# A change to a kernel

A Trainium2 kernel in raw Bass for eight cores. Each change is traced through the code before it is run; then its result is given, and at the end why.

## The inputs

From the reference program:

~~~python
D_MODEL = 2048
BATCH = 2
SEQ = 4096
DEPTH = 1
DEC_BATCH = 8
DEC_SEQ = 64
PAST_LEN = 4096
N_HEADS = 8
HEAD_DIM = 128
ATTN_W = N_HEADS * HEAD_DIM
CONV_CH = D_MODEL - ATTN_W
CONV_WIDTH = 3
IN_COLS = 3 * ATTN_W + 3 * CONV_CH
D_FF = ((8 * D_MODEL + 3 * 256 - 1) // (3 * 256)) * 256
QBLOCK = 128
EPS = 1e-6
def setup_inputs(seed: int = 0) -> dict:
    key = jax.random.key(seed)
    ks = jax.random.split(key, 20)
    f32 = jnp.float32
    nrm = lambda k, shape, s: jax.random.normal(k, shape, f32) * s
    return {
        "x_prompt": nrm(ks[0], (BATCH, SEQ, D_MODEL), 1.0),
        "x_sample": nrm(ks[1], (DEC_BATCH, DEC_SEQ, D_MODEL), 1.0),
        "cache_k": nrm(ks[2], (DEPTH, DEC_BATCH, PAST_LEN, N_HEADS, HEAD_DIM), 1.0),
        "cache_v": nrm(ks[3], (DEPTH, DEC_BATCH, PAST_LEN, N_HEADS, HEAD_DIM), 1.0),
        "state_conv": nrm(ks[4], (DEPTH, DEC_BATCH, CONV_WIDTH - 1, CONV_CH), 1.0),
        "g_norm1": 1.0 + nrm(ks[5], (DEPTH, D_MODEL), 0.01),
        "w_in": nrm(ks[6], (DEPTH, D_MODEL, IN_COLS), D_MODEL ** -0.5),
        "g_q": 1.0 + nrm(ks[7], (DEPTH, HEAD_DIM), 0.01),
        "g_k": 1.0 + nrm(ks[8], (DEPTH, HEAD_DIM), 0.01),
        "conv_w": nrm(ks[9], (DEPTH, CONV_WIDTH, CONV_CH), CONV_WIDTH ** -0.5),
        "g_attn_out": 1.0 + nrm(ks[10], (DEPTH, ATTN_W), 0.01),
        "g_conv_out": 1.0 + nrm(ks[11], (DEPTH, CONV_CH), 0.01),
        "w_out": nrm(ks[12], (DEPTH, D_MODEL, D_MODEL), D_MODEL ** -0.5),
        "g_norm2": 1.0 + nrm(ks[13], (DEPTH, D_MODEL), 0.01),
        "w_gate": nrm(ks[14], (DEPTH, D_MODEL, D_FF), D_MODEL ** -0.5),
        "w_up": nrm(ks[15], (DEPTH, D_MODEL, D_FF), D_MODEL ** -0.5),
        "w_down": nrm(ks[16], (DEPTH, D_FF, D_MODEL), D_FF ** -0.5),
    }
~~~

## The kernel

This version passes the check below. Parts that the changes do not touch are left out, as marked.

~~~python
import contextlib
import numpy as np
import ml_dtypes
import concourse.bass as bass
import concourse.mybir as mybir
from concourse.bass_utils import run_bass_kernel_spmd
F32 = mybir.dt.float32
BF = mybir.dt.bfloat16
AF = mybir.ActivationFunctionType
ALU = mybir.AluOpType
EPS = 1e-6
NEG = -30000.0
D = 2048
DFF = 5632
NOWN = 1088
# ... lines 16 to 18 left out
        self.eng, self.sem, self.n = eng, sem, 0
# ... lines 20 to 25 left out
def build():
# ... lines 27 to 38 left out
    din("gaT", [128, 8]); din("gcT", [128, 8]); din("cwT", [128, 24]); din("scT", [128, 16])
# ... lines 40 to 45 left out
    with contextlib.ExitStack() as es:
        uid = [0]
        def sem(name, stack=None):
            uid[0] += 1
            return (stack or es).enter_context(nc.semaphore(f"{name}_{uid[0]}"))
        def sb(name, shape, dt, stack=None):
            uid[0] += 1
            return (stack or es).enter_context(nc.sbuf_tensor(f"{name}_{uid[0]}", list(shape), dt))
# ... lines 54 to 58 left out
        gaT = sb("gaTs", [128, 8], F32); gcT = sb("gcTs", [128, 8], F32)
# ... lines 60 to 67 left out
        consts = (("ident", identb), ("negT", negTb), ("negU", negUb), ("maskp", maskpb), ("masks", masksb),
                  ("onesb", onesb), ("gaT", gaT), ("gcT", gcT), ("cwT", cwT), ("scT", scT),
                  ("gqbc", gqs), ("gkbc", gkb))
        with nc.Block() as blk:
# ... lines 72 to 77 left out
            def _(dve):
                dve.wait_ge(s_c, 16 * len(consts))
                dve.tensor_scalar(out=gqs[:], in0=gqs[:], scalar1=float(128.0 ** -0.5), scalar2=None, op0=ALU.mult)
        mblocks = [(m, 128) for m in range(8)] + [(8, 64)]
        tiles = [(0, 512), (512, 512), (1024, 64)]
        with contextlib.ExitStack() as esM:
            mixA = sb("mixA", [128, 8, NOWN], BF, esM)
            mixC = sb("mixC", [128, 8, NOWN], BF, esM)
            with contextlib.ExitStack() as esQ:
# ... lines 87 to 89 left out
                stage_a(nc, d, sb, ps, sem, tr, w_in_v, mixA, mixC, qT, knew, vnew, gqs, gkb)
                stage_mix(nc, d, sb, ps, sem, tr, w_in_v, qT, knew, vnew, identb, negTb, negUb, maskpb, masksb, onesb, gaT,
                          mixA, ssq_a, mixC, cwT, scT, gcT, ssq_c)
            with contextlib.ExitStack() as esC:
                x1 = sb("x1", [128, 9, D], F32, esC)
                stage_out(nc, d, sb, ps, sem, mblocks, mixA, mixC, x1, ssq_a, ssq_c, lna, lnc, ra, rc)
# ... lines 96 to 99 left out
def stage_a(nc, d, sb, ps, sem, tr, w_in_v, spare0, spare1, qT, knew, vnew, gqs, gkb):
    with contextlib.ExitStack() as es:
# ... lines 102 to 139 left out
        s_g = sem("g1"); s_w = [sem(f"w{i}") for i in range(6)]
# ... lines 141 to 169 left out
        with nc.Block() as blk:
# ... lines 171 to 215 left out
            def _(pool):
                for i, c0 in enumerate((1024, 1536, 2048, 2560, 0, 512)):
                    for half in range(2):
                        pool.dma_start(out=w[i][:, half * 8:(half + 1) * 8, :],
                                       in_=w_in_v[:, half * 8:(half + 1) * 8, c0:c0 + 512]).then_inc(s_w[i], 16)
# ... lines 221 to 232 left out
            def _(act):
                ch = Chain(act, s_as)
                def front(bi):
# ... lines 236 to 240 left out
                    ch.step(act.activation(out=hn[i2][:R, :], in_=xb[i2][:R, :], func=AF.Square, accum_out=ss[i2][:R, :]))
# ... lines 242 to 245 left out
                def head_rstd(bi, kind, o):
# ... lines 247 to 250 left out
                    for h in range(4):
                        ch.step(act.activation(out=junk[:R, h * 128:(h + 1) * 128], in_=pKV[use % 4][:R, h * 128:(h + 1) * 128],
                                               func=AF.Square, accum_out=ssk[i2][:R, o + h:o + h + 1]))
# ... lines 254 to 305 left out
            def _(dve):
                n_rk = [0]
                def norm_x(bi):
# ... lines 309 to 311 left out
                    dve.scalar_tensor_tensor(out=hn[i2][:R, :], in0=xb[i2][:R, :], scalar=rs[i2][:R, :], in1=g1b[:R, :],
                                             op0=ALU.mult, op1=ALU.mult).then_inc(s_hn, 1)
# ... lines 314 to 322 left out
                def norm_half(bi, kind, o, dst, hf, r0, r1, g):
                    i2 = bi % 2
                    use = use_of[bi, kind]
                    for h in range(4):
                        c = hf * 512 + h * 128
                        ins = dve.scalar_tensor_tensor(out=dst[r0:r1, c:c + 128], in0=pKV[use % 4][r0:r1, h * 128:(h + 1) * 128],
                                                       scalar=rk[i2][r0:r1, o + h:o + h + 1], in1=g[r0:r1, :],
                                                       op0=ALU.mult, op1=ALU.mult)
# ... lines 331 to 361 left out
            def _(pe):
# ... lines 363 to 371 left out
                def project(bi, kind, wi, lhs):
                    R = rows(bi)
                    use = use_of[bi, kind]
                    if bi == 0 or kind[0] == "q" and q_of[bi] == 0:
                        pe.wait_ge(s_w[wi], 32)
# ... lines 377 to 387 left out
                    project(bi, "k1", 1, lambda kc: hnT[i2][:, kc, :R])
                    if bi + 1 < NB:
                        transpose_x(bi + 1)
                    project(bi, "v0", 2, lambda kc: hnT[i2][:, kc, :R])
                    project(bi, "v1", 3, lambda kc: hnT[i2][:, kc, :R])
                    if bi == SMP:
                        project(bi, "q0", 4, lambda kc: hnT[i2][:, kc, :R])
                        project(bi, "q1", 5, lambda kc: hnT[i2][:, kc, :R])
                    elif queries(bi):
                        hb = hblk[(bi // 4) % 2]
                        pe.wait_ge(s_hb, hb_of[bi])
                        project(bi, "q0", 4, lambda kc: hb[:, kc, 2:130])
                        project(bi, "q1", 5, lambda kc: hb[:, kc, 2:130])
                    pe.wait_ge(s_kn, kn_of[bi, "k1"])
                    if bi >= 1:
                        pe.wait_ge(s_kT, bi)
                    for h in range(8):
                        ins = tr(pe, pKT[:, h, :R], kbf[i2][:R, h * 128:(h + 1) * 128])
                    ins.then_inc(s_trk, 1)
                    if queries(bi):
                        pe.wait_ge(s_kn, kn_of[bi, "q1"])
                        if q_of[bi] >= 1:
                            pe.wait_ge(s_qT, q_of[bi])
                        for h in range(8):
                            ins = tr(pe, pQT[:, h, :R], qbf[:R, h * 128:(h + 1) * 128])
                        ins.then_inc(s_trq, 1)
def stage_mix(nc, d, sb, ps, sem, tr, w_in_v, qT, knew, vnew, identb, negTb, negUb, maskpb, masksb, onesb, gaT,
              mixA, ssq_a, mixC, cwT, scT, gcT, ssq_c):
    with contextlib.ExitStack() as es:
        kTh = [sb(f"kTh{i}", [128, 4096], BF, es) for i in range(2)]
        Vh = [sb(f"Vh{i}", [128, 16, 256], BF, es) for i in range(2)]
        kst = [sb(f"kstc{i}", [128, 2, 1024], BF, es) for i in range(2)]
        hTo = sb("hTo", [128, 16, NCV], BF, es)
        flat = hTo[:, :, :].rearrange("p k t -> p (k t)")
        vst = [flat[:, i * 2048:(i + 1) * 2048].rearrange("p (m n) -> p m n", m=2) for i in range(5)]
        kTs = [flat[:, (5 + i) * 2048:(6 + i) * 2048].rearrange("p (a b) -> p a b", b=128) for i in range(2)]
        wc = [sb(f"wc{i}", [128, 3, 16, 128], BF, es) for i in range(2)]
        c32 = sb("c32", [128, 390], F32, es)
        u32 = [sb(f"u32{i}", [128, 390], F32, es) for i in range(2)]
        t1 = sb("t1", [128, 384], F32, es)
        oc32 = [sb(f"oc32{i}", [128, 384], F32, es) for i in range(2)]
        osqc = sb("osqc", [128, 384], F32, es)
        cacc = sb("cacc", [128, NOWN], F32, es)
        cpT = sb("cpT", [128, 16], F32, es); csT = sb("csT", [128, 16], F32, es)
        ef = [sb(f"ef{i}", [128, 3, 512], BF, es) for i in range(4)]
        tt = [sb(f"tt{i}", [128, 512], BF, es) for i in range(2)]
        lg = [sb(f"lg{i}", [128, 512], BF, es) for i in range(2)]
        rr = [sb(f"rr{i}", [128, 512], BF, es) for i in range(2)]
        wt = [sb(f"wt{i}", [128, 2, 512], BF, es) for i in range(3)]
        o32 = [sb(f"o32{i}", [128, 512], F32, es) for i in range(2)]
        osq = sb("osq", [128, 512], F32, es)
        oacc = sb("oacc", [128, NOWN], F32, es)
        pS = [ps(f"pS{i}", [128, 2, 512], F32, es) for i in range(2)]
        pR = ps("pR", [128, 512], F32, es)
        pO = ps("pO", [128, 512], F32, es)
        pX = [ps(f"pX{i}", [128, 512], F32, es) for i in range(2)]
        pC = [t[:, :].bitcast(BF).rearrange("p (a b) -> p a b", b=128) for t in pX]
        units, seqs = [], []
        for h in range(8):
            for s in range(2):
                top = 8 * s + 7
                for P in range(top, -1, -1):
                    c0 = max(0, P // 2 - 4 * s) * 128
                    units.append(dict(seq=len(seqs), first=P == top, last=P == 0, c0=c0, P=P, h=h, s=s,
                                      mask=P // 2 >= 4 * s and P % 2 == 1))
                seqs.append((h, s))
        first_smp = len(units)
        for P in range(16, -1, -1):
            units.append(dict(seq=len(seqs), first=P == 16, last=P == 0, c0=0, P=P, h=None, s=2, mask=False))
        seqs.append((None, 2))
        NU, NS = len(units), len(seqs)
        last_of = {u['seq']: ui for ui, u in enumerate(units) if u['last']}
        def c_of(P):
            return 15 - P
        tiles = [(0, 390), (390, 390), (780, 324)]
        work = [(g, ti) for g in range(8) for ti in range(3)]
        order = (1, 2, 0)
        fill, n = [0] * (NU + 3), 0
        for it in range(first_smp - 6):
            if it >= 18:
                fill[it] = min({0: 8, 128: 7, 256: 6, 384: 4}[units[it]['c0']], 1152 - n)
            if it == first_smp - 7:
                fill[it] = 1152 - n
            n += fill[it]
        done, n = [], 0
        for it in range(first_smp):
            n += fill[it]
            while len(done) < n // 16:
                done.append(it)
        at_u = [done[3 * c + 1] + 1 for c in range(24)]
        at_o = [max(at_u[c] + 3, done[3 * c + 2] + 1) for c in range(24)]
        s_kvl = [[sem("kva0"), sem("kva1")], [sem("kvb0"), sem("kvb1")]]
        s_ck = [sem("ck0"), sem("ck1")]; s_cv = [sem(f"cv{i}") for i in range(5)]
        s_C = sem("C"); s_kTs = [sem("kTsA"), sem("kTsD")]
        s_S = sem("S"); s_E = sem("E"); s_f = sem("f"); s_T = sem("T"); s_L = sem("L"); s_tri = sem("tri"); s_R = sem("R")
        s_w = sem("w"); s_O = sem("O"); s_oc = sem("oc"); s_mx = sem("mx"); s_sq = sem("sq"); s_sum = sem("sum")
        s_hi = sem("hi"); s_M = sem("M"); s_ps = sem("ps")
        s_h = [sem(f"hl{i}") for i in range(3)]; s_wc = [sem("wc0"), sem("wc1")]; s_G = sem("G"); s_c = sem("c32")
        s_u = sem("u"); s_co = sem("co"); s_csq = sem("csq"); s_csum = sem("csum"); s_cs = sem("cs")
        s_out = sem("cvo"); s_ds = sem("dsc")
        release = []
        for c in range(24):
            release += [(s_c, c + 1), (s_u, c + 1), (s_co, c + 1)]
        with nc.Block() as blk:
            @blk.sync
            def _(sp):
                for h in range(8):
                    b = h % 2
                    if h >= 2:
                        sp.wait_ge(s_O, last_of[2 * (h - 2) + 1] + 1)
                    for hf in range(2):
                        sp.dma_start(out=kTh[b][:, hf * 2048:(hf + 1) * 2048],
                                     in_=d["k_keep"][h, :, hf * 2048:(hf + 1) * 2048]).then_inc(s_kvl[hf][b], 16)
                        sp.dma_start(out=Vh[b][:, hf * 8:(hf + 1) * 8, :],
                                     in_=d["v_keep"][h, :, hf * 8:(hf + 1) * 8, :]).then_inc(s_kvl[hf][b], 16)
                    if h == 0:
                        for ti, (T0, n) in enumerate(tiles):
                            sp.dma_start(out=hTo[:, :, T0:T0 + n], in_=d["h_keep"][:, :, T0:T0 + n]).then_inc(s_h[ti], 16)
                sp.wait_ge(s_cs, 16)
                sp.dma_start(out=d["conv_pT"][:, :], in_=cpT[:, :]).then_inc(s_out, 16)
                sp.dma_start(out=d["conv_sT"][:, :], in_=csT[:, :]).then_inc(s_out, 16)
                sp.wait_ge(s_out, 32)
            @blk.gpsimd
            def _(pool):
                ckv = d["ck"].rearrange("(P p m) n -> P p m n", p=128, m=2)
                cvv = d["cv"].rearrange("(P p m) n -> P p m n", p=128, m=2)
                def load_keys(c):
                    if c >= 2:
                        pool.wait_ge(s_C, c - 1)
                    pool.dma_start(out=kst[c % 2][:, :, :], in_=ckv[15 - c]).then_inc(s_ck[c % 2], 16)
                def load_values(c):
                    if c >= 5:
                        pool.wait_ge(s_O, first_smp + c - 3)
                    else:
                        pool.wait_ge(s_G, 72)
                    pool.dma_start(out=vst[c % 5][:, :, :], in_=cvv[15 - c]).then_inc(s_cv[c % 5], 16)
                def load_w(g):
                    if g >= 2:
                        pool.wait_ge(s_G, 9 * (g - 1))
                    for j in order:
                        c0 = 3072 + 1024 * j + g * 128
                        pool.dma_start(out=wc[g % 2][:, j, :, :], in_=w_in_v[:, :, c0:c0 + 128]).then_inc(s_wc[g % 2], 16)
                def conv_out(c):
# ... lines 531 to 545 stand in the diff
                        pool.tensor_copy(out=acc, in_=osqc[:, :n]).then_inc(s_csum, 1)
                    else:
# ... lines 548 to 566 stand in the diff
                        if h == 0:
                            pool.tensor_copy(out=acc, in_=osq[:, :]).then_inc(s_sum, 1)
                        else:
                            pool.tensor_tensor(out=acc, in0=acc, in1=osq[:, :], op=ALU.add).then_inc(s_sum, 1)
                    else:
                        pool.tensor_tensor(out=osq[:, 0:256], in0=osq[:, 0:256], in1=osq[:, 256:512], op=ALU.add).then_inc(s_ps, 1)
                        pool.wait_ge(s_ps, 1)
                        pool.tensor_tensor(out=osq[:, 0:128], in0=osq[:, 0:128], in1=osq[:, 128:256], op=ALU.add).then_inc(s_ps, 1)
                        pool.wait_ge(s_ps, 2)
                        pool.tensor_tensor(out=oacc[:, 1024:1088], in0=osq[:, 0:64], in1=osq[:, 64:128], op=ALU.add).then_inc(s_sum, 1)
                load_w(0)
                load_w(1)
                for it in range(NU + 3):
                    for c in range(24):
                        if at_o[c] + 1 == it:
                            conv_out(c)
                    for g in range(2, 8):
                        if done[9 * (g - 1) - 1] + 1 == it:
                            load_w(g)
                    if it == first_smp - 24:
                        load_keys(0)
                        load_keys(1)
                    if it == first_smp:
                        for c in range(5):
                            load_values(c)
                    if first_smp < it <= first_smp + 16:
                        c = it - first_smp - 1
                        if 2 <= c + 2 < 16:
# ... lines 595 to 601 stand in the diff
                def cache_keys(P):
                    c = c_of(P)
                    pe.wait_ge(s_ck[c % 2], 16 * (c // 2 + 1))
                    if c == 0:
                        pe.wait_ge(s_co, 24)
                    if c >= 1:
                        pe.wait_ge(s_kTs[0], c)
                        pe.wait_ge(s_kTs[1], c)
                    for h in range(8):
                        for m in range(2):
                            ins = tr(pe, pC[h // 4][:, 2 * (h % 4) + m, :], kst[c % 2][:, m, h * 128:(h + 1) * 128])
                    ins.then_inc(s_C, 1)
                def scores(ui):
                    u = units[ui]; b = ui % 2; c0 = u['c0']; h = u['h']; P = u['P']
                    if ui >= 2:
                        pe.wait_ge(s_E, ui - 1)
                    if h is not None:
                        if u['first']:
                            pe.wait_ge(s_kvl[u['s']][h % 2], 32 * (h // 2 + 1))
                        for m in range(2):
                            ins = pe.matmul(pS[b][:, m, c0:512], lhsT=kTh[h % 2][:, P * 256 + m * 128:P * 256 + (m + 1) * 128],
                                            rhs=qT[:, h, u['s'] * 512 + c0:(u['s'] + 1) * 512], start=True, stop=not u['mask'])
                            if u['mask']:
                                ins = pe.matmul(pS[b][:, m, c0:c0 + 128], lhsT=identb[:, :], rhs=maskpb[:, m * 128:(m + 1) * 128],
                                                start=False, stop=True)
                    elif P == 16:
                        for hh in range(8):
                            pe.matmul(pS[b][:, 0, hh * 64:(hh + 1) * 64], lhsT=knew[:, hh, :], rhs=qT[:, hh, 1024:1088],
                                      start=hh == 0, stop=False)
                        pe.matmul(pS[b][:, 0, :], lhsT=identb[:, :], rhs=masksb[:, 0:512], start=False, stop=True)
                        ins = pe.matmul(pS[b][:, 1, :], lhsT=identb[:, :], rhs=masksb[:, 512:1024], start=True, stop=True)
                    else:
                        c = c_of(P)
                        pe.wait_ge(s_kTs[0], c + 1)
                        pe.wait_ge(s_kTs[1], c + 1)
                        for m in range(2):
                            for hh in range(8):
                                ins = pe.matmul(pS[b][:, m, hh * 64:(hh + 1) * 64], lhsT=kTs[c % 2][:, 2 * hh + m, :],
                                                rhs=qT[:, hh, 1024:1088], start=hh == 0, stop=hh == 7)
                    ins.then_inc(s_S, 1)
                def triangle(ui):
                    u = units[ui]; c0 = u['c0']
                    pe.wait_ge(s_L, ui + 1)
                    if u['first'] and ui >= 1:
                        pe.wait_ge(s_R, ui)
                    pe.matmul(pR[:, c0:512], lhsT=negTb[:, :], rhs=lg[ui % 2][:, c0:512], start=u['first'], stop=True, skip_group_check=True
                              ).then_inc(s_tri, 1)
                def rest(ui):
                    u = units[ui]; c0 = u['c0']
                    if not u['last']:
                        pe.wait_ge(s_R, ui + 1)
                        pe.matmul(pR[:, c0:512], lhsT=negUb[:, :], rhs=lg[ui % 2][:, c0:512], start=False, stop=True, skip_group_check=True)
                def output(ui):
                    u = units[ui]; c0 = u['c0']; h = u['h']; P = u['P']; sq = u['seq']; w = wt[ui % 3]
                    pe.wait_ge(s_w, ui + 1)
                    if u['first'] and sq >= 1:
                        pe.wait_ge(s_oc, sq)
                    if h is not None:
                        c1 = c0
                        if u['mask'] and not u['first']:
                            c1 = c0 + 128
                            pe.matmul(pO[:, c0:c1], lhsT=Vh[h % 2][:, P, 0:128], rhs=w[:, 0, c0:c1], start=False, stop=False)
                        pe.matmul(pO[:, c1:512], lhsT=Vh[h % 2][:, P, 0:128], rhs=w[:, 0, c1:512], start=u['first'], stop=False)
                        ins = pe.matmul(pO[:, c0:512], lhsT=Vh[h % 2][:, P, 128:256], rhs=w[:, 1, c0:512], start=False, stop=u['last'])
                    elif P == 16:
                        for hh in range(8):
                            ins = pe.matmul(pO[:, hh * 64:(hh + 1) * 64], lhsT=vnew[:, hh * 128:(hh + 1) * 128],
                                            rhs=w[:, 0, hh * 64:(hh + 1) * 64], start=hh == 0, stop=False)
                    else:
                        c = c_of(P)
                        pe.wait_ge(s_cv[c % 5], 16 * (c // 5 + 1))
                        for m in range(2):
                            for hh in range(8):
                                ins = pe.matmul(pO[:, hh * 64:(hh + 1) * 64], lhsT=vst[c % 5][:, m, hh * 128:(hh + 1) * 128],
                                                rhs=w[:, m, hh * 64:(hh + 1) * 64], start=False, stop=u['last'] and m == 1 and hh == 7)
                    ins.then_inc(s_O, 1)
                n_cv = [0]
                def conv(count):
                    for _ in range(count):
                        k, kc = divmod(n_cv[0], 16)
                        n_cv[0] += 1
                        c, k3 = divmod(k, 3)
                        g, ti = work[c]
                        T0, n = tiles[ti]
                        if kc == 0:
                            if ti == 0 and k3 == 0:
                                pe.wait_ge(s_wc[g % 2], 48 * (g // 2 + 1))
                            if g == 0 and k3 == 0:
                                pe.wait_ge(s_h[ti], 16)
                            if k >= 2:
                                pe.wait_ge(*release[k - 2])
                        ins = pe.matmul(pX[k % 2][:, :n], lhsT=wc[g % 2][:, order[k3], kc, :], rhs=hTo[:, kc, T0:T0 + n],
                                        start=kc == 0, stop=kc == 15)
                        if kc == 15:
                            ins.then_inc(s_G, 1)
                scores(0)
                for it in range(NU + 3):
                    if it + 1 < NU:
                        scores(it + 1)
                    if it - 3 >= 0:
                        output(it - 3)
                    conv(fill[it] // 2)
                    if it + 1 < NU and it + 1 >= first_smp and units[it + 1]['P'] >= 1:
                        cache_keys(units[it + 1]['P'] - 1)
                    if 0 <= it - 2 < NU:
                        rest(it - 2)
                    conv(fill[it] - fill[it] // 2)
                    if 0 <= it - 1 < NU:
                        triangle(it - 1)
                pe.wait_ge(s_hi, 4)
                for acc, hi, lo in ((pO, ef[0], ef[1]), (pR, ef[2], ef[3])):
                    hi = hi[:, :, :].rearrange("p a b -> p (a b)")
                    lo = lo[:, :, :].rearrange("p a b -> p (a b)")
                    for m in range(9):
                        R = 128 if m < 8 else 64
                        pe.matmul(acc[:R, m:m + 1], lhsT=hi[:, m * 128:m * 128 + R], rhs=onesb[:, :], start=True, stop=False)
                        ins = pe.matmul(acc[:R, m:m + 1], lhsT=lo[:, m * 128:m * 128 + R], rhs=onesb[:, :], start=False, stop=True)
                    ins.then_inc(s_M, 1)
            @blk.scalar
            def _(act):
                def move_cache(c):
                    act.wait_ge(s_C, c + 1)
# ... lines 724 to 730 stand in the diff
                        if it >= 4:
                            act.wait_ge(s_w, it - 3)
                        act.activation(out=ef[it % 4][:, 0:3:2, c0:512],
                                       in_=pS[it % 2][:, :, c0:512], func=AF.Exp).then_inc(s_E, 1)
                    if 0 <= it - 2 < NU:
                        ui = it - 2
                        c0 = units[ui]['c0']
                        act.wait_ge(s_tri, ui + 1)
                        if ui >= 2:
                            act.wait_ge(s_w, ui - 1)
                        act.activation(out=rr[ui % 2][:, c0:512], in_=pR[:, c0:512], func=AF.Exp).then_inc(s_R, 1)
                    if 0 <= it - 1 < NU:
                        ui = it - 1
# ... lines 744 to 750 stand in the diff
                            if c >= 1:
                                act.wait_ge(s_u, c)
                            act.activation(out=c32[:, :n], in_=pX[(3 * c) % 2][:, :n], func=AF.Copy).then_inc(s_c, 1)
                    if it + 1 < NU and it + 1 >= first_smp and units[it + 1]['P'] >= 1:
                        move_cache(c_of(units[it + 1]['P'] - 1))
            @blk.vector
            def _(dve):
                ch = Chain(dve, s_ds)
                def move_cache(c):
                    dve.wait_ge(s_C, c + 1)
                    if c >= 2:
                        dve.wait_ge(s_S, first_smp + c)
                    dve.tensor_copy(out=kTs[c % 2][:, 8:16, :], in_=pC[1][:, :, :]).then_inc(s_kTs[1], 1)
                def blocks_of(c):
                    u = u32[c % 2]
                    if work[c][1] < 2:
                        return [(u[:, 0:390].rearrange("p (b t) -> p b t", t=130), t1[:, 0:384].rearrange("p (b t) -> p b t", t=128), 128)]
                    return [(u[:, 0:260].rearrange("p (b t) -> p b t", t=130), t1[:, 0:256].rearrange("p (b t) -> p b t", t=128), 128),
                            (u[:, 260:326].rearrange("p (b t) -> p b t", t=66), t1[:, 256:320].rearrange("p (b t) -> p b t", t=64), 64)]
                def conv_u(c):
                    g, ti = work[c]
                    u, ph = u32[c % 2], pX[(3 * c + 1) % 2]
                    dve.wait_ge(s_c, c + 1)
                    dve.wait_ge(s_G, 3 * c + 2)
                    if c >= 3:
                        dve.wait_ge(s_cs, 2 * (c // 3))
                    if ti < 2:
                        dve.tensor_tensor(out=u[:, :390], in0=ph[:, :390], in1=c32[:, :390], op=ALU.mult).then_inc(s_u, 1)
                    else:
                        dve.tensor_tensor(out=u[:, 0:260], in0=ph[:, 0:260], in1=c32[:, 0:260], op=ALU.mult)
                        dve.tensor_copy(out=u[:, 260:262], in_=scT[:, 2 * g:2 * g + 2])
                        dve.tensor_tensor(out=u[:, 262:326], in0=ph[:, 260:324], in1=c32[:, 260:324], op=ALU.mult).then_inc(s_u, 1)
                def conv_tap(c, tap):
                    g, ti = work[c]
                    w = cwT[:, 3 * g + tap:3 * g + tap + 1]
                    if tap == 2:
                        dve.wait_ge(s_u, c + 1)
                    ch.settle()
                    for U, T, n in blocks_of(c):
                        if tap == 2:
                            ch.step(dve.tensor_scalar(out=T, in0=U[:, :, 2:2 + n], scalar1=w, scalar2=None, op0=ALU.mult))
                        else:
                            ch.step(dve.scalar_tensor_tensor(out=T, in0=U[:, :, tap:tap + n], scalar=w, in1=T, op0=ALU.mult, op1=ALU.add))
                def conv_gate(c):
                    g, ti = work[c]
                    o, pb = oc32[c % 2], pX[(3 * c + 2) % 2]
                    T = blocks_of(c)[0][1]
                    dve.wait_ge(s_G, 3 * c + 3)
                    if c >= 2:
                        dve.wait_ge(s_csq, c - 1)
                    ch.settle()
                    if ti < 2:
                        dve.tensor_tensor(out=o[:, 0:384].rearrange("p (b t) -> p b t", t=128),
                                          in0=pb[:, 0:390].rearrange("p (b t) -> p b t", t=130)[:, :, 2:130], in1=T,
                                          op=ALU.mult).then_inc(s_co, 1)
                    else:
# ... lines 807 to 813 stand in the diff
                        dve.wait_ge(s_E, it + 1)
                        dve.scalar_tensor_tensor(out=e[:, 1, c0:512], in0=e[:, 0, c0:512], scalar=1.0, in1=e[:, 2, c0:512],
                                                 op0=ALU.add, op1=ALU.mult).then_inc(s_f, 1)
                        dve.wait_ge(s_f, it + 1)
                        if it >= 2:
                            dve.wait_ge(s_L, it - 1)
                        dve.tensor_tensor(out=tt[it % 2][:, c0:512], in0=e[:, 0, c0:512], in1=e[:, 1, c0:512], op=ALU.add).then_inc(s_T, 1)
                    if 0 <= it - 2 < NU:
                        ui = it - 2
                        c0 = units[ui]['c0']
                        n = 512 - c0
                        dve.wait_ge(s_R, ui + 1)
                        if ui >= 3:
# ... lines 827 to 838 stand in the diff
                        if at_u[c] < it <= at_u[c] + 3:
# ... lines 840 to 845 stand in the diff
                dve.wait_ge(s_csum, 24)
                for i, (acc, hi, lo) in enumerate(((oacc, ef[0], ef[1]), (cacc, ef[2], ef[3]))):
                    hi = hi[:, :, :].rearrange("p a b -> p (a b)")
                    lo = lo[:, :, :].rearrange("p a b -> p (a b)")
                    dve.tensor_copy(out=hi[:, 0:NOWN], in_=acc[:, :]).then_inc(s_hi, 1)
                    dve.wait_ge(s_hi, 2 * i + 1)
                    dve.tensor_tensor(out=lo[:, 0:NOWN], in0=acc[:, :], in1=hi[:, 0:NOWN], op=ALU.subtract).then_inc(s_hi, 1)
                dve.wait_ge(s_M, 2)
                for acc, ssq in ((pO, ssq_a), (pR, ssq_c)):
                    dve.tensor_copy(out=ssq[:, 0:8], in_=acc[:, 0:8])
                    dve.tensor_copy(out=ssq[:64, 8:9], in_=acc[:64, 8:9])
def stage_out(nc, d, sb, ps, sem, mblocks, mixA, mixC, x1, ssq_a, ssq_c, lna, lnc, ra, rc):
    with contextlib.ExitStack() as es:
        wo = [sb(f"wo{i}", [128, 16, 512], BF, es) for i in range(2)]
        pA = [ps(f"pA{i}", [128, 512], F32, es) for i in range(2)]
        pC = [ps(f"pC{i}", [128, 512], F32, es) for i in range(2)]
        w_out_v = d["w_out"].rearrange("(kc p) n -> p kc n", p=128)
        s_x = [sem(f"xl{i}") for i in range(9)]
        s_one = sem("one"); s_wo = [sem("wo0"), sem("wo1")]; s_as = sem("aso"); s_r = sem("r"); s_A = sem("A"); s_C = sem("C")
        s_fA = sem("fA"); s_fC = sem("fC")
        NM = len(mblocks)
        work = [(nn, m, R) for nn in range(4) for m, R in mblocks]
        with nc.Block() as blk:
            @blk.sync
            def _(sp):
                for m, R in mblocks:
                    src = d["x_own"][m * 128:(m + 1) * 128, :] if m < 8 else d["x_smp"][:, :]
                    sp.dma_start(out=x1[:R, m, :], in_=src).then_inc(s_x[m], 16)
            @blk.gpsimd
            def _(pool):
                pool.memset(ssq_a[64:128, 8:9], 1.0).then_inc(s_one, 1)
                pool.memset(ssq_c[64:128, 8:9], 1.0).then_inc(s_one, 1)
                for nn in range(4):
                    if nn >= 2:
                        pool.wait_ge(s_C, (nn - 1) * NM)
                    for half in range(2):
                        pool.dma_start(out=wo[nn % 2][:, half * 8:(half + 1) * 8, :],
                                       in_=w_out_v[:, half * 8:(half + 1) * 8, nn * 512:(nn + 1) * 512]).then_inc(s_wo[nn % 2], 16)
            @blk.scalar
            def _(act):
                ch = Chain(act, s_as)
                act.wait_ge(s_one, 2)
                for src, ln, dst in ((ssq_a, lna, ra), (ssq_c, lnc, rc)):
                    ch.step(act.activation(out=ln[:, :], in_=src[:, :], func=AF.Ln, scale=1.0 / 1024, bias=EPS))
                    ch.settle()
                    act.activation(out=dst[:, :], in_=ln[:, :], func=AF.Exp, scale=-0.5).then_inc(s_r, 1)
            @blk.tensor
            def _(pe):
                for c, (nn, m, R) in enumerate(work):
# ... lines 895 to 899 left out
                    for kc in range(8):
                        ins = pe.matmul(pA[b][:R, :], lhsT=mixA[:, kc, m * 128:m * 128 + R], rhs=wo[nn % 2][:, kc, :],
# ... lines 902 to 905 left out
                    for kc in range(8):
                        ins = pe.matmul(pC[b][:R, :], lhsT=mixC[:, kc, m * 128:m * 128 + R], rhs=wo[nn % 2][:, 8 + kc, :],
# ... lines 908 to 910 left out
            def _(dve):
                dve.wait_ge(s_r, 2)
                for c, (nn, m, R) in enumerate(work):
# ... lines 914 to 918 left out
                    dve.scalar_tensor_tensor(out=xs, in0=pA[b][:R, :], scalar=ra[:R, m:m + 1], in1=xs, op0=ALU.mult,
                                             op1=ALU.add).then_inc(s_fA, 1)
                    dve.wait_ge(s_fA, c + 1)
                    dve.wait_ge(s_C, c + 1)
                    dve.scalar_tensor_tensor(out=xs, in0=pC[b][:R, :], scalar=rc[:R, m:m + 1], in1=xs, op0=ALU.mult,
                                             op1=ALU.add).then_inc(s_fC, 1)
def stage_norm(nc, d, sb, ps, sem, tr, x1, mblocks, dstT):
    with contextlib.ExitStack() as es:
# ... lines 927 to 935 left out
        with nc.Block() as blk:
# ... lines 937 to 940 left out
            def _(act):
# ... lines 942 to 946 left out
                for idx, (xa, R, dst) in enumerate(items):
# ... lines 948 to 950 left out
                    ch.step(act.activation(out=hn[i2][:R, :], in_=xa, func=AF.Square, accum_out=ss[i2][:R, :]))
# ... lines 952 to 958 left out
            def _(dve):
                dve.wait_ge(s_g, 16)
                for idx, (xa, R, dst) in enumerate(items):
                    i2 = idx % 2
                    dve.wait_ge(s_rs, idx + 1)
                    dve.scalar_tensor_tensor(out=hn[i2][:R, :], in0=xa, scalar=rs[i2][:R, :], in1=gb[:R, :],
                                             op0=ALU.mult, op1=ALU.mult).then_inc(s_hn, 1)
# ... lines 966 to 978 left out
def stage_ffn(nc, d, sb, ps, sem, tiles, mblocks, h2T, x1):
    GW = 256
    NG = DFF // GW
    with contextlib.ExitStack() as es:
# ... lines 983 to 1008 left out
        with nc.Block() as blk:
# ... lines 1010 to 1071 left out
            def _(dve):
                for kind, G, i, c in steps:
                    wi = G % 2
                    if kind == "gu":
# ... lines 1076 to 1081 left out
                        dve.tensor_tensor(out=aT[wi][:, f, T0:T0 + n], in0=pUt[b][:, :n], in1=sg[b][:, :n], op=ALU.mult).then_inc(s_aT, 1)
                    else:
# ... lines 1084 to 1088 left out
                        dve.tensor_tensor(out=xs, in0=xs, in1=pD[c % 4][:R, :], op=ALU.add).then_inc(s_x, 1)
# ... lines 1090 to 1112 left out
def kernel(x_prompt, x_sample, cache_k, cache_v, state_conv, g_norm1, w_in, g_q, g_k, conv_w,
# ... lines 1114 to 1120 left out
    shared = dict(
# ... lines 1122 to 1126 left out
        gaT=np.ascontiguousarray(f(g_attn_out)[0].reshape(8, 128).T),
        gcT=np.ascontiguousarray(f(g_conv_out)[0].reshape(8, 128).T),
# ... lines 1129 to 1138 left out
        m.update(x_ctx=xc, x_own=np.ascontiguousarray(xo), x_smp=x_sample[c], ck=cache_k[0, c].reshape(4096, 1024), cv=cache_v[0, c].reshape(4096, 1024),
                 scT=np.ascontiguousarray(state_conv[0, c].reshape(2, 8, 128).transpose(2, 1, 0).reshape(128, 16)))
# ... lines 1141 to 1158 left out
~~~

## The check

Each version is built for the chip and then run in the instruction-level simulator with its race detector on. The run must end, and the outputs must be finite and agree with the reference within bounds. A version can fail by a data race, a semaphore race, a deadlock, NaN or inf, wrong values, a read of memory that it has not written, or a refusal by the build. The simulator fills memory that was never written with NaN and refuses most reads of bytes that still belong to an earlier tile. The race detector takes semaphore waits and drains, with what follows from them, as order. Queue order serves between TensorE's matmuls and transposes, except in the row-tile case below; on another engine it does not order a compute instruction's write after an earlier compute instruction's read, whatever the distance. It also counts as data races, when nothing orders them, two engines on one PSUM bank and 32-partition quadrant, reads included; two matmuls from different row tiles of one tiling mode into one bank and quadrant; and two Pool instructions in which different Q7 cores both read or both write the same 16 partitions, the cores being counted from each operand's start partition. A wait on an engine's compute instruction covers its earlier compute instructions. Most reads of SBUF or PSUM bytes last written under another tensor's name are refused, padding included.

## Change 1, to the kernel above

~~~diff
--- before.py
+++ after.py
@@ -531,15 +531,10 @@
                     g, ti = work[c]
                     b = c % 2
                     n = 384 if ti < 2 else 320
-                    pool.wait_ge(s_co, c + 1)
                     if ti == 2:
+                        pool.wait_ge(s_co, c + 1)
                         pool.tensor_copy(out=cpT[:, 2 * g:2 * g + 2], in_=u32[b][:, 258:260]).then_inc(s_cs, 1)
                         pool.tensor_copy(out=csT[:, 2 * g:2 * g + 2], in_=u32[b][:, 324:326]).then_inc(s_cs, 1)
-                    if c >= 1:
-                        pool.wait_ge(s_csum, c)
-                    pool.tensor_scalar(out=mixC[:, g, ti * 384:ti * 384 + n], in0=oc32[b][:, :n], scalar1=gcT[:, g:g + 1], scalar2=None,
-                                       op0=ALU.mult)
-                    pool.tensor_tensor(out=osqc[:, :n], in0=oc32[b][:, :n], in1=oc32[b][:, :n], op=ALU.mult).then_inc(s_csq, 1)
                     pool.wait_ge(s_csq, c + 1)
                     acc = cacc[:, ti * 384:ti * 384 + n]
                     if g == 0:
@@ -548,19 +543,6 @@
                         pool.tensor_tensor(out=acc, in0=acc, in1=osqc[:, :n], op=ALU.add).then_inc(s_csum, 1)
                 def attn_out(sq):
                     h, s = seqs[sq]
-                    b = sq % 2
-                    pool.wait_ge(s_oc, sq + 1)
-                    if sq >= 1:
-                        pool.wait_ge(s_sum, sq)
-                    pool.tensor_tensor(out=osq[:, :], in0=o32[b][:, :], in1=o32[b][:, :], op=ALU.mult).then_inc(s_sq, 1)
-                    if h is not None:
-                        pool.tensor_scalar(out=mixA[:, h, s * 512:(s + 1) * 512], in0=o32[b][:, :], scalar1=gaT[:, h:h + 1],
-                                           scalar2=None, op0=ALU.mult).then_inc(s_mx, 1)
-                    else:
-                        for hh in range(8):
-                            ins = pool.tensor_scalar(out=mixA[:, hh, 1024:1088], in0=o32[b][:, hh * 64:(hh + 1) * 64],
-                                                     scalar1=gaT[:, hh:hh + 1], scalar2=None, op0=ALU.mult)
-                        ins.then_inc(s_mx, 1)
                     pool.wait_ge(s_sq, sq + 1)
                     if h is not None:
                         acc = oacc[:, s * 512:(s + 1) * 512]
@@ -595,7 +577,7 @@
                             load_keys(c + 2)
                         if 5 <= c < 16:
                             load_values(c)
-                    if it >= 3 and units[it - 3]['last']:
+                    if 3 <= it < NU + 3 and units[it - 3]['last']:
                         attn_out(units[it - 3]['seq'])
             @blk.tensor
             def _(pe):
@@ -724,7 +706,7 @@
                     if c >= 2:
                         act.wait_ge(s_S, first_smp + c)
                     act.activation(out=kTs[c % 2][:, 0:8, :], in_=pC[0][:, :, :], func=AF.Copy).then_inc(s_kTs[0], 1)
-                for it in range(NU + 2):
+                for it in range(NU + 4):
                     if it < NU:
                         u = units[it]; c0 = u['c0']
                         act.wait_ge(s_S, it + 1)
@@ -744,7 +726,19 @@
                         c0 = units[ui]['c0']
                         act.wait_ge(s_T, ui + 1)
                         act.activation(out=lg[ui % 2][:, c0:512], in_=tt[ui % 2][:, c0:512], func=AF.Ln, bias=1.0).then_inc(s_L, 1)
+                    if 4 <= it and units[it - 4]['last']:
+                        sq = units[it - 4]['seq']
+                        act.wait_ge(s_oc, sq + 1)
+                        if sq >= 1:
+                            act.wait_ge(s_sum, sq)
+                        act.activation(out=osq[:, :], in_=o32[sq % 2][:, :], func=AF.Square).then_inc(s_sq, 1)
                     for c in range(24):
+                        if at_o[c] + 1 == it:
+                            n = 384 if work[c][1] < 2 else 320
+                            act.wait_ge(s_co, c + 1)
+                            if c >= 1:
+                                act.wait_ge(s_csum, c)
+                            act.activation(out=osqc[:, :n], in_=oc32[c % 2][:, :n], func=AF.Square).then_inc(s_csq, 1)
                         if done[3 * c] == it:
                             n = tiles[work[c][1]][1]
                             act.wait_ge(s_G, 3 * c + 1)
@@ -807,7 +801,7 @@
                         dve.tensor_tensor(out=o[:, 0:256].rearrange("p (b t) -> p b t", t=128),
                                           in0=pb[:, 0:260].rearrange("p (b t) -> p b t", t=130)[:, :, 2:130], in1=T, op=ALU.mult)
                         dve.tensor_tensor(out=o[:, 256:320], in0=pb[:, 260:324], in1=t1[:, 256:320], op=ALU.mult).then_inc(s_co, 1)
-                for it in range(NU + 3):
+                for it in range(NU + 4):
                     if it < NU:
                         c0 = units[it]['c0']
                         e = ef[it % 4]
@@ -827,12 +821,25 @@
                             dve.wait_ge(s_O, ui - 2)
                         dve.tensor_tensor(out=wt[ui % 3][:, :, c0:512], in0=ef[ui % 4][:, 0:2, c0:512],
                                           in1=rr[ui % 2][:, c0:512].unsqueeze(1).to_broadcast([128, 2, n]), op=ALU.mult).then_inc(s_w, 1)
-                    if it >= 3 and units[it - 3]['last']:
+                    if 3 <= it < NU + 3 and units[it - 3]['last']:
                         sq = units[it - 3]['seq']
                         dve.wait_ge(s_O, it - 2)
                         if sq >= 2:
-                            dve.wait_ge(s_mx, sq - 1)
+                            dve.wait_ge(s_sq, sq - 1)
                         dve.tensor_copy(out=o32[sq % 2][:, :], in_=pO[:, :]).then_inc(s_oc, 1)
+                    if 4 <= it and units[it - 4]['last']:
+                        sq = units[it - 4]['seq']
+                        h, s = seqs[sq]
+                        o = o32[sq % 2]
+                        dve.wait_ge(s_oc, sq + 1)
+                        if h is not None:
+                            dve.tensor_scalar(out=mixA[:, h, s * 512:(s + 1) * 512], in0=o[:, :], scalar1=gaT[:, h:h + 1],
+                                              scalar2=None, op0=ALU.mult).then_inc(s_mx, 1)
+                        else:
+                            for hh in range(8):
+                                ins = dve.tensor_scalar(out=mixA[:, hh, 1024:1088], in0=o[:, hh * 64:(hh + 1) * 64],
+                                                        scalar1=gaT[:, hh:hh + 1], scalar2=None, op0=ALU.mult)
+                            ins.then_inc(s_mx, 1)
                     for c in range(24):
                         if it == at_u[c]:
                             conv_u(c)
@@ -840,6 +847,12 @@
                             conv_tap(c, 2 - (it - at_u[c] - 1))
                         if it == at_o[c]:
                             conv_gate(c)
+                        if it == at_o[c] + 1:
+                            g, ti = work[c]
+                            n = 384 if ti < 2 else 320
+                            dve.wait_ge(s_co, c + 1)
+                            dve.tensor_scalar(out=mixC[:, g, ti * 384:ti * 384 + n], in0=oc32[c % 2][:, :n], scalar1=gcT[:, g:g + 1],
+                                              scalar2=None, op0=ALU.mult)
                     if it + 1 < NU and it + 1 >= first_smp and units[it + 1]['P'] >= 1:
                         move_cache(c_of(units[it + 1]['P'] - 1))
                 dve.wait_ge(s_sum, NS)
~~~

### Trace

**Step 1. The hunks in order.**
- `conv_out`: `wait_ge(s_co, c + 1)` moves under `ti == 2`. Pool loses the s_csum wait, the mixC scaling and the osqc square. It keeps the cpT/csT copies and the cacc sums.
- `attn_out`: Pool loses the s_oc and s_sum waits, the osq square and the mixA scaling. It keeps the oacc sums.
- The Pool guard becomes `3 <= it < NU + 3`.
- ACT: range NU + 4, with new squares o32→osq (s_sq) and oc32→osqc (s_csq).
- DVE: range NU + 4, the o32 overwrite waits on s_sq instead of s_mx, and there are new mixA scaling (s_mx) and mixC scaling.

**Step 2. Schedule numbers.** Each head has 8 + 16 = 24 units, so first_smp = 192, NU = 209 and NS = 17. Fill per head is 50 + 114 = 164. Six units of head 0 give 48, heads 1 to 6 bring n to 1032, and it=184 ends at 1140. Then fill[185] = 12, so done[71] = 185. at_u[23] = 185 (n passes 1136 at it=184) and at_o[23] = max(188, 186) = 188, so its square, scaling and sum fall at it=189. at_u[22] = 178 and at_o[22] = 181. Normal spacing of c is 48 matmuls at no more than 8 a trip, at least about 6 trips.

**Step 3. Index bounds.** Does a longer loop run past `units`? The largest it is 212 on ACT and DVE. `units[it - 4]` is then units[208], the last unit, sq=16. DVE's `units[it - 3]` would be 209, but the new guard stops it at it=211. The other branches that index `units` test `it < NU`, `0 <= it - 1 < NU`, `0 <= it - 2 < NU` or `it + 1 < NU`. All 17 sequences are served: L=7 at it=11, L=208 at it=212.

**Step 4. osq.** ACT writes osq for sq after `act.wait_ge(s_sum, sq)`, so Pool's sum for sq-1 has read it. Pool reads after `pool.wait_ge(s_sq, sq + 1)`. For sq=0 there is no earlier reader. For sq=16 Pool folds osq in place with its s_ps waits, after s_sq reaches 17. Both directions are ordered.

**Step 5. Pool's own accumulators.** Removing `pool.wait_ge(s_sum, sq)` and `pool.wait_ge(s_csum, c)` removes Pool's wait on its previous sum; is `acc` read before it is settled? For sq=2, ACT squares only after s_sum ≥ 2, then raises s_sq to 3, and Pool waits for 3. The order passes through ACT. The conv side is the same: ACT waits `s_csum, c`, Pool waits `s_csq, c + 1`. For c=3 in cacc[0:384], Pool's c=0 write is covered by s_csum ≥ 3. All operands start at partition 0, so the Q7 cores match as well.

**Step 6. osqc.** ACT's overwrite for c follows s_csum ≥ c, that is, Pool's read for c-1. Widths agree: 384 or 320 on both sides. ACT's read of oc32 follows s_co ≥ c + 1; for ti == 2 the increment sits on the second product, which covers the first. Nothing is read unwritten.

**Step 7. o32 overwritten.** `dve.tensor_copy(out=o32[sq % 2]...)` waits `s_sq, sq - 1`, so ACT's square of sq-2 is done. DVE's own tensor_scalar read of sq-2 is no longer named, since s_mx has lost its wait. Does anything order this write after that read? Take sq=2: the sq=0 read is at it=11 and the overwrite at it=34. In between DVE runs `dve.wait_ge(s_f, it + 1)` on its own later instruction in every trip, and a wait on an instruction covers its earlier ones. For sq=16, overwrite at it=211, the sq=14 read is at 179 (L=175), with s_f waits through it=208. The gap is closed by s_f.

**Step 8. oc32 overwritten.** conv_gate(c) waits `s_csq, c - 1`, ACT's square of c-2. DVE's mixC read of c-2 is at at_o[c-2] + 1, about ten trips earlier, with s_f waits between; all lie below it=209. Same-engine reads after writes carry waits too: `dve.wait_ge(s_co, c + 1)` before mixC and `dve.wait_ge(s_oc, sq + 1)` before mixA. The Trainium skill's vector engine page says the pipeline drain alone does not make such a read safe, and these waits are present.

**Step 9. u32 and Pool's narrowed s_co wait.** For ti < 2 Pool touches only osqc and cacc, so s_co is not needed. For ti == 2 the wait remains before the copies. conv_u(c) waits s_cs ≥ 2·(c//3): c=4 reuses u32[0] from c=2 and needs 2, which it waits for.

**Step 10. Deadlock, steady state.** Pool's trip L+3 now waits on ACT's trip L+4, ahead of Pool's own position. Does ACT L+4 need Pool work behind that point? Before the square, ACT needs s_S, s_w, s_tri, s_T and s_oc, from PE and DVE at trips up to L+4, and s_sum from Pool's previous sequence, at least 8 trips back. DVE needs Pool only through s_cs: conv_u(c) at at_u[c] wants conv_out(c-1) at at_o[c-1] + 1, at 22/23 trip 182 against 185. Pool getting to 182 needs ACT up to 182, which needs DVE up to 181. The order descends. ACT's conv square wants s_csum from about six trips back. PE's weights wait on load_w, whose only wait is s_G from the trip before. No circle here.

**Step 11. Deadlock at the cache boundary.** L=191: Pool at it=194 issues load_keys(3), then attn_out(15) waits on ACT trip 195, so load_keys(4) comes only after that. ACT 195 needs scores(195), c=2, loaded at Pool 193. It also needs triangle(193), which PE issues at it=194 after cache_keys(12), that is chunk 3; chunk 3 is issued before attn_out on Pool, and its wait s_C ≥ 2 was met at PE trip 192. s_oc 16 comes from output(191) at PE 194. ACT's move_cache(3) at trip 194 needs only s_C 4. Thus the square at 195 does not need chunk 4. The last: Pool at it=211 waits on ACT 212, which needs DVE 211 and s_sum 16; no loads remain.

**Step 12. Legality and initial data.** ACT Square is SBUF to SBUF fp32, the same function used elsewhere. DVE tensor_scalar has one SBUF tensor input and an fp32 [128, 1] scalar, all starting at partition 0. gaT and gcT belong to `consts`, and the first block's DVE waits for all of them. PSUM access is unchanged in kind: o32 and oc32 are SBUF, so no bank gains a second engine.

**Step 13. Counters and the tail.** s_sq and s_csq are raised only by ACT, s_mx only by DVE, s_csum and s_sum only by Pool; each has one in-order source. s_mx has no waiter. The tail waits s_sum 17 and s_csum 24. mixA and mixC are read by stage_out in a later block; DVE's later self-wait on s_hi follows the last scaling. ef is rewritten after s_sum 17, which traces through s_sq, s_oc and s_O to s_w.

**Step 14. Weighing.** No fault was found. The riskiest new access is the o32 overwrite after DVE's own scaling read, closed by `dve.wait_ge(s_f, it + 1)`; next is Pool's cross-trip wait, closed by load_keys(3) being issued ahead of attn_out(15). The forecast is a pass.

Verdict before the run: it passes the check (chance of passing: 90 in 100).

### Result

The version passed the check. It also gave the right result on a Trainium2 chip.

## Why change 1 passed

A near version failed with a data race:

~~~text
PsumBankConflict: PSUM bank conflict (core 0): DVE READ(pO_137) and the earlier Activation READ(pO_137) both use PSUM bank 5, partitions 0-31, and nothing orders them: the earlier instruction is Activation instruction #776 and engine DVE is only synchronized with Activation instructions through #774.
Prior Instruction I-10798 : ACT Activation out=[dt.float32@osq0_131_set:[[512, 128], [1, 512]]] in=[dt.float32@pO_137_set:[[512, 128], [1, 512]], 0, 1, 0] func=ActivationFunctionType.Square  update:S[sq_164]++1
[cut]
~~~

From that version to this one (the hunks that bear on the fault; 4 others are left out):

~~~diff
--- before.py
+++ after.py
@@ -435,5 +435,6 @@
         rr = [sb(f"rr{i}", [128, 512], BF, es) for i in range(2)]
         wt = [sb(f"wt{i}", [128, 2, 512], BF, es) for i in range(3)]
-        osq = [sb(f"osq{i}", [128, 512], F32, es) for i in range(2)]
+        o32 = [sb(f"o32{i}", [128, 512], F32, es) for i in range(2)]
+        osq = sb("osq", [128, 512], F32, es)
         oacc = sb("oacc", [128, NOWN], F32, es)
         pS = [ps(f"pS{i}", [128, 2, 512], F32, es) for i in range(2)]
@@ -480,5 +481,5 @@
         s_C = sem("C"); s_kTs = [sem("kTsA"), sem("kTsD")]
         s_S = sem("S"); s_E = sem("E"); s_f = sem("f"); s_T = sem("T"); s_L = sem("L"); s_tri = sem("tri"); s_R = sem("R")
-        s_w = sem("w"); s_O = sem("O"); s_mx = sem("mx"); s_sq = sem("sq"); s_sum = sem("sum")
+        s_w = sem("w"); s_O = sem("O"); s_oc = sem("oc"); s_mx = sem("mx"); s_sq = sem("sq"); s_sum = sem("sum")
         s_hi = sem("hi"); s_M = sem("M"); s_ps = sem("ps")
         s_h = [sem(f"hl{i}") for i in range(3)]; s_wc = [sem("wc0"), sem("wc1")]; s_G = sem("G"); s_c = sem("c32")
@@ -638,6 +638,5 @@
                     pe.wait_ge(s_w, ui + 1)
                     if u['first'] and sq >= 1:
-                        pe.wait_ge(s_mx, sq)
-                        pe.wait_ge(s_sq, sq)
+                        pe.wait_ge(s_oc, sq)
                     if h is not None:
                         c1 = c0
@@ -728,10 +727,10 @@
                         act.wait_ge(s_T, ui + 1)
                         act.activation(out=lg[ui % 2][:, c0:512], in_=tt[ui % 2][:, c0:512], func=AF.Ln, bias=1.0).then_inc(s_L, 1)
-                    if it >= 3 and units[it - 3]['last']:
-                        sq = units[it - 3]['seq']
-                        act.wait_ge(s_O, it - 2)
-                        if sq >= 2:
-                            act.wait_ge(s_sum, sq - 1)
-                        act.activation(out=osq[sq % 2][:, :], in_=pO[:, :], func=AF.Square).then_inc(s_sq, 1)
+                    if 4 <= it and units[it - 4]['last']:
+                        sq = units[it - 4]['seq']
+                        act.wait_ge(s_oc, sq + 1)
+                        if sq >= 1:
+                            act.wait_ge(s_sum, sq)
+                        act.activation(out=osq[:, :], in_=o32[sq % 2][:, :], func=AF.Square).then_inc(s_sq, 1)
                     for c in range(24):
                         if at_o[c] + 1 == it:
@@ -823,14 +822,21 @@
                         dve.tensor_tensor(out=wt[ui % 3][:, :, c0:512], in0=ef[ui % 4][:, 0:2, c0:512],
                                           in1=rr[ui % 2][:, c0:512].unsqueeze(1).to_broadcast([128, 2, n]), op=ALU.mult).then_inc(s_w, 1)
-                    if it >= 3 and units[it - 3]['last']:
+                    if 3 <= it < NU + 3 and units[it - 3]['last']:
                         sq = units[it - 3]['seq']
                         dve.wait_ge(s_O, it - 2)
+                        if sq >= 2:
+                            dve.wait_ge(s_sq, sq - 1)
+                        dve.tensor_copy(out=o32[sq % 2][:, :], in_=pO[:, :]).then_inc(s_oc, 1)
+                    if 4 <= it and units[it - 4]['last']:
+                        sq = units[it - 4]['seq']
                         h, s = seqs[sq]
+                        o = o32[sq % 2]
+                        dve.wait_ge(s_oc, sq + 1)
                         if h is not None:
-                            dve.tensor_scalar(out=mixA[:, h, s * 512:(s + 1) * 512], in0=pO[:, :], scalar1=gaT[:, h:h + 1],
+                            dve.tensor_scalar(out=mixA[:, h, s * 512:(s + 1) * 512], in0=o[:, :], scalar1=gaT[:, h:h + 1],
                                               scalar2=None, op0=ALU.mult).then_inc(s_mx, 1)
                         else:
                             for hh in range(8):
-                                ins = dve.tensor_scalar(out=mixA[:, hh, 1024:1088], in0=pO[:, hh * 64:(hh + 1) * 64],
+                                ins = dve.tensor_scalar(out=mixA[:, hh, 1024:1088], in0=o[:, hh * 64:(hh + 1) * 64],
                                                         scalar1=gaT[:, hh:hh + 1], scalar2=None, op0=ALU.mult)
                             ins.then_inc(s_mx, 1)
~~~

The easiest place to break is the readout of `pO` after `output`. The squaring moved to ACT and the scaling to DVE; had both read the accumulator itself, two engines would share one PSUM bank. Here DVE alone reads it, after `dve.wait_ge(s_O, it - 2)`: `dve.tensor_copy(out=o32[sq % 2][:, :], in_=pO[:, :]).then_inc(s_oc, 1)`. ACT then squares `in_=o32[sq % 2][:, :]` behind `act.wait_ge(s_oc, sq + 1)`, and DVE scales from `o`, both in SBUF. PE reopens `pO` for the next sequence only after `pe.wait_ge(s_oc, sq)`.

The near version squared `in_=pO[:, :]` on ACT while DVE's `tensor_scalar` took `in0=pO[:, :]`. Each waited for `s_O`, and ACT from the third sequence on also for Pool's `s_sum` of an earlier sequence; neither waited for the other's read, so nothing ordered the two. The message names this pair: a DVE read against Activation instruction #776, bank 5, partitions 0-31, with DVE synchronized only through #774.

The deciding rule is the check's: two engines on one bank and quadrant race, reads included. The Trainium skill's PSUM page agrees, reporting read against read as a hardware collision with mostly wrong data. The near version on a chip: not run; the changed version ran correctly there.

Reuse of `o32` is held by `dve.wait_ge(s_sq, sq - 1)` for ACT's read and by the per-unit `s_f` waits for DVE's own read.

The trace in hindsight. The forecast was right. Step 12 holds the point the near version shows, in one sentence: "o32 and oc32 are SBUF, so no bank gains a second engine". The trace ranked the `o32` overwrite and Pool's cross-trip wait higher, and never quoted PE's `pe.wait_ge(s_oc, sq)`.

Step 10 is false in "wants conv_out(c-1)" and its example "22/23": the wait is `2 * (c // 3)`, so conv_u(23) needs 14, reached with conv_out(20). Only c divisible by 3 needs c-1. Step 11 is false in "needs only s_C 4": move_cache(3) also waits for `s_S` ≥ 195, which ACT's trip 194 has already met. Neither changes the finding.

The run settles the doubts about deadlock and about `o32` reuse. No step rested on left-out lines.

To carry over. When work on a PSUM result is split between ACT and DVE, check whether both read the bank without a wait between them; reads alone collide, and one engine copying to SBUF, with the other and PE's next group waiting on that copy, removes it.
